# Transformer stack with gated FFNs, mLSTM mixer, sparse attention and convolution

A Trainium2 kernel in raw Bass, and a series of changes to it. Each change is traced through the code, then its result is given.

The kernel sends 512 tokens of width 1024 through normalised gated FFNs, an attention and mLSTM mixer, top-128 sparse attention and a convolution layer. Weights stream by DMA into four RAW slots; ACT and a subtraction split each into a high part WH and a low part WL in three slots, and `fm` sums three partial products per block in PSUM. `Queues.put` appends an instruction to one engine's list, precedes it with semaphore waits for the tokens it is given, and returns a token holding the new count. Generators in `background` are advanced by `pump()`, so their instructions are interleaved with the projections' matmuls. Many SBUF tensors share bytes, and `q.now()` gives the current PE, ACT, DVE and Pool counts so that a reuse can wait for all earlier work.

## The inputs

The reference program's inputs, by name, type and shape:

~~~text
x: float32 [1, 512, 1024]
ffn1_pre_g: float32 [1, 1024]
ffn1_w_gate: float32 [1, 1024, 2816]
ffn1_w_up: float32 [1, 1024, 2816]
ffn1_w_down: float32 [1, 2816, 1024]
ffn1_post_g: float32 [1, 1024]
mix_pre_g: float32 [1, 1024]
w_in: float32 [1, 1024, 10760]
conv_w: float32 [1, 4, 2048]
conv_b: float32 [1, 2048]
mlstm_i_bias: float32 [1, 4]
mlstm_f_bias: float32 [1, 4]
mlstm_head_g: float32 [1, 1024]
w_att_branch: float32 [1, 512, 1024]
w_mlstm_branch: float32 [1, 1024, 1024]
w_out: float32 [1, 1024, 1024]
mix_post_g: float32 [1, 1024]
ffn2_pre_g: float32 [1, 1024]
ffn2_w_gate: float32 [1, 1024, 2816]
ffn2_w_up: float32 [1, 1024, 2816]
ffn2_w_down: float32 [1, 2816, 1024]
ffn2_post_g: float32 [1, 1024]
c_2: float32 [1, 1024]
positions_2: int32 [1, 512]
ada_w_2: float32 [2, 1024, 6144]
ada_b_2: float32 [2, 6144]
norm1_g_2: float32 [2, 1024]
norm2_g_2: float32 [2, 1024]
attn_w_in_2: float32 [1, 1024, 2120]
attn_q_norm_g_2: float32 [1, 64]
attn_k_norm_g_2: float32 [1, 64]
idx_k_ln_g_2: float32 [1, 64]
idx_k_ln_b_2: float32 [1, 64]
attn_w_out_2: float32 [1, 1024, 1024]
conv_w_in_2: float32 [1, 1024, 3072]
conv_w_2: float32 [1, 3, 1024]
conv_w_out_2: float32 [1, 1024, 1024]
ffn_w_gate_2: float32 [2, 1024, 2816]
ffn_w_up_2: float32 [2, 1024, 2816]
ffn_w_down_2: float32 [2, 2816, 1024]
~~~

## The kernel

This version passes the check below. Parts that the changes do not touch are left out, as marked.

~~~python
from contextlib import ExitStack
import numpy as np
import concourse.bass as bass
from concourse import mybir
F32 = mybir.dt.float32
F32R = mybir.dt.float32r
I32 = mybir.dt.int32
ALU = mybir.AluOpType
ACT = mybir.ActivationFunctionType
AX = mybir.AxisListType
P = 128
T = 512
D = 1024
DK = D // P
FF = 2816
FK = FF // P
EPS = 1e-6
NEG = -3.0e38
MASKED = -1.0e30
NRAW = 4
NSPL = 3
INV_2PI = 0.15915494309189535
PI_A = 6.28125
PI_B = 1.9350051879882812e-03
PI_C = 3.0199157663446332e-07
PI = 3.141592653589793
ROUND = 12582912.0
SIN_MAX = 3.1415925
C_ID, C_ONE, C_EPS, C_INVF, C_LOW, C_TRI, C_B64, C_R1, C_R2, C_SEL = (
    0, 128, 256, 257, 260, 388, 516, 644, 676, 804)
C_N = 1316
# ... lines 32 to 61 left out
    def __init__(self, aps):
        self.aps, self.free, self.n = list(aps), [None] * len(aps), 0
    def take(self):
        i = self.n % len(self.aps)
        self.n += 1
        return i, self.aps[i], self.free[i]
class Queues:
    def __init__(self, sems):
        self.sems = sems
        self.ops = {e: [] for e in ("pe", "act", "dve", "pool", "sp")}
        self.count = {s: 0 for s in sems}
        self.seen = {e: {} for e in self.ops}
    def put(self, eng, fn, a, k, w, sem, step):
        q, seen = self.ops[eng], self.seen[eng]
        for t in w:
            if t is not None and seen.get(t[0], 0) < t[1]:
                seen[t[0]] = t[1]
                q.append(("wait", self.sems[t[0]], t[1]))
        if sem is None:
            q.append(("op", fn, a, k, None, 0))
            return None
        self.count[sem] += step
        q.append(("op", fn, a, k, self.sems[sem], step))
        return (sem, self.count[sem])
    def now(self):
        return [(s, self.count[s]) for s in ("pe", "act", "dve", "pool")]
    def run(self, eng, e):
        for op in self.ops[eng]:
            if op[0] == "wait":
                e.wait_ge(op[1], op[2])
            else:
                ins = op[1](*op[2], **op[3])
                if op[4] is not None:
                    ins.then_inc(op[4], op[5])
class Split:
    def __init__(self, hi, lo):
        self.hi, self.lo, self.tok, self.hi_tok = hi, lo, {}, {}
def program(nc, q, mem, A, out, cst, cs_tab, fm_tab, plan):
    chunks = []
    V, S, G, PE, SP = nc.vector, nc.scalar, nc.gpsimd, nc.tensor, nc.sync
    def dve(fn, *a, w=(), **k):
        return q.put("dve", fn, a, k, w, "dve", 1)
    def act(fn, *a, w=(), **k):
        return q.put("act", fn, a, k, w, "act", 1)
    def pool(fn, *a, w=(), **k):
        return q.put("pool", fn, a, k, w, "pool", 1)
    def mm(o, l, r, start, stop, w=(), done=False):
        return q.put("pe", PE.matmul, (o, l, r), dict(start=start, stop=stop), w, "pe" if done else None, 1)
    def tr(o, i, ident, w=(), done=False):
        return q.put("pe", PE.transpose, (o, i, ident), {}, w, "pe" if done else None, 1)
    def load(o, i, sem, w=(), eng="sp"):
        fn = SP.dma_start if eng == "sp" else G.dma_start
        return q.put(eng, fn, (o, i), {}, w, sem, 16)
    C = mem["C"]
    ident, ones = C[:, C_ID:C_ID + P], C[:, C_ONE:C_ONE + P]
    eps = C[:, C_EPS:C_EPS + 1]
    X, HH, HL, F16 = mem["X"], mem["HH"], mem["HL"], mem["F16"]
    TS = mem["TS"]
    PS = mem["PS"]
    VT, MOD, SM = mem["VT"], mem["MOD"], mem["SM"]
    bfree = [None] * 8
    def bank(b):
        return PS[:, b, :]
    st = dict(use=0, dma=0, spl=0, hold=False)
    raw_tok, spl_tok, pe_done = {}, {}, {}
    RAW, WH, WL = mem["RAW"], mem["WH"], mem["WL"]
    def issue_dma(j):
        pieces, nk = plan[j]
        r = j % NRAW
        for c0, ap in pieces:
            n = ap.shape[1]
            tok = load(RAW[:, r, 0:nk, c0:c0 + n], ap.rearrange("(k p) n -> p k n", p=P), f"raw{r}",
                       w=[spl_tok.get(j - NRAW)])
        raw_tok[j] = tok
    def issue_split(j):
        pieces, nk = plan[j]
        r, s = j % NRAW, j % NSPL
        wd = max(c0 + ap.shape[1] for c0, ap in pieces)
        prev = pe_done.get(j - NSPL)
        t = act(S.activation, WH[:, s, 0:nk, 0:wd], RAW[:, r, 0:nk, 0:wd], ACT.Copy, w=[raw_tok[j], prev])
        spl_tok[j] = dve(V.tensor_tensor, WL[:, s, 0:nk, 0:wd], RAW[:, r, 0:nk, 0:wd],
                         WH[:, s, 0:nk, 0:wd].bitcast(F32), ALU.subtract, w=[t, raw_tok[j], prev])
    def advance(i):
        while True:
            j = st["dma"]
            if j < len(plan) and j <= i + NRAW and (j < NRAW or j - NRAW in spl_tok):
                issue_dma(j)
                st["dma"] += 1
                continue
            j = st["spl"]
            if not st["hold"] and j < st["dma"] and j < i + NSPL and (j < NSPL or j - NSPL in pe_done):
                issue_split(j)
                st["spl"] += 1
                continue
            break
    def use(pieces, nk):
        i = st["use"]
        st["use"] += 1
        chunks.append((pieces, nk))
        if plan is None:
            return i, WH[:, 0], WL[:, 0], None
        advance(i)
        s = i % NSPL
        return i, WH[:, s], WL[:, s], spl_tok[i]
    def wslice(w, r0, nk, c0, n):
        return [(0, w[r0:r0 + nk * P, c0:c0 + n])]
    background = []
    def pump():
        for g in list(background):
            try:
                next(g)
            except StopIteration:
                background.remove(g)
    def drain():
        while background:
            pump()
    busy = [False] * 8
    def grab(pool_):
        while True:
            for b in pool_:
                if not busy[b]:
                    busy[b] = True
                    pool_.remove(b)
                    pool_.append(b)
                    return b
            yield
    def release(b, t):
        bfree[b] = t
        busy[b] = False
    def fm(pieces, nk, x, kt0, b, first=True, last=True, n=P):
        i, wh, wl, wt = use(pieces, nk)
        o = PS[0:n, b, :]
        for k in range(nk):
            kk = kt0 + k
            w = [wt, x.tok.get(kk)] + ([bfree[b]] if first and k == 0 else [])
            end = last and k == nk - 1
            mm(o, wh[:, k, 0:n], x.hi[:, kk, :], first and k == 0, False, w=w)
            mm(o, wh[:, k, 0:n], x.lo[:, kk, :], False, False)
            t = mm(o, wl[:, k, 0:n], x.hi[:, kk, :], False, end, done=k == nk - 1)
            if k == nk - 1:
                pe_done[i] = t
            if k % 2:
                pump()
        ada_step()
        return t
    def fm_head(chs, x, each=None, after=None):
        used = [use(pieces, DK) for pieces, _ in chs]
        for k in range(DK):
            if each:
                each(k)
            for (_, b), (i, wh, wl, wt) in zip(chs, used):
                w = [wt, x.hi_tok.get(k)] + ([bfree[b]] if k == 0 else [])
                mm(bank(b), wh[:, k, :], x.hi[:, k, :], k == 0, False, w=w)
                mm(bank(b), wl[:, k, :], x.hi[:, k, :], False, False)
            toks = []
            for (_, b), (i, wh, wl, wt) in zip(chs, used):
                t = mm(bank(b), wh[:, k, :], x.lo[:, k, :], False, k == DK - 1, w=[x.tok.get(k)], done=k == DK - 1)
                toks.append(t)
                if k == DK - 1:
                    pe_done[i] = t
            if after:
                after(k)
        for _ in chs:
            ada_step()
        if plan is not None:
            advance(st["use"])
        return toks
# ... lines 229 to 240 left out
    XR, VS = mem["XR"], mem["VS"]
    def rows(ap):
        if len(ap.shape) == 2:
            return ap.rearrange("a (r c) -> (a r) c", c=P)
        return ap.rearrange("a j (r c) -> (a j r) c", c=P)
# ... lines 246 to 253 left out
    col, n_all, sizes, t_vs = {}, 0, [], [None] * 4
    def load_stage(g, eng):
        nonlocal n_all
        r = 0
# ... lines 258 to 273 left out
    IB, FB = mem["IB"], mem["FB"]
# ... lines 275 to 277 left out
    def vec(name, k=0):
        c = col[name] + k
        return VT[:, c:c + 1]
# ... lines 281 to 284 left out
    CA, ADA, ASUM = mem["CA"], mem["ADA"], mem["ASUM"]
    ada = dict(n=0, sum=None, read=None, ca=None, mod=None)
    ada_in, ada_done = {}, {}
    def ada_load(m):
        if m < 192:
            c, k = (m // 8) % 12, m % 8
            ada_in[m] = load(ADA[:, m % 2, :], A["ada_w_2"][m // 96][k * P:(k + 1) * P, c * 512:(c + 1) * 512],
                             f"ada{m % 2}", w=[ada_done.get(m - 2)])
    def ada_step():
        m = ada["n"]
        if m > 192:
            return
        if m and m % 8 == 0:
            if busy[6]:
                return
            for j in range(4):
                t = mm(PS[:, 6, j:j + 1], ASUM[:, j * P:(j + 1) * P], ones[:, 0:1], True, True,
                       w=[ada["sum"], bfree[6]], done=j == 3)
            ada["read"] = t
            a = m // 2 - 4
            c = col["ada_b_2"] + a
            ada["mod"] = bfree[6] = dve(V.tensor_tensor, MOD[:, a:a + 4], PS[:, 6, 0:4], VT[:, c:c + 4], ALU.add, w=[t])
        if m < 192:
            k = m % 8
            w = [ada_in[m], ada["ca"], ada["read"], ada["sum"]]
            if k == 0:
                t = pool(G.tensor_scalar, ASUM[:, :], ADA[:, m % 2, :], CA[:, 0:1], None, ALU.mult, w=w)
            else:
                src = ADA[:, m % 2, :]
                t = pool(G.tensor_scalar, src, src, CA[:, k:k + 1], None, ALU.mult, w=w)
                t = pool(G.tensor_tensor, ASUM[:, :], ASUM[:, :], src, ALU.add, w=[t])
            ada["sum"] = ada_done[m] = t
            ada_load(m + 2)
        ada["n"] += 1
# ... lines 319 to 325 left out
    RB, CB = 4, 5
    def sqrt_table():
        ss["pre"] = act(S.activation, RC[:, 4:5], eps, ACT.Sqrt, w=[t_c, ss["pre"]])
    def sumsq(src, w):
        if ss["n"] == 0:
            t0 = act(S.activation, acc, src, ACT.Square, w=list(w) + [ss["free"]])
            ss["tok"] = t0
            sqrt_table()
        else:
            i, ap, fr = sq.take()
            t0 = act(S.activation, ap, src, ACT.Square, w=list(w) + [fr])
            if ss["n"] == DK - 1:
                ss["last"] = i, ap, t0
            else:
                ss["tok"] = sq.free[i] = dve(V.tensor_tensor, acc, acc, ap, ALU.add, w=[t0, ss["tok"]])
        ss["n"] += 1
        return t0
    def column_sums(src, first, last, w):
        for tb in range(4):
            t = q.put("pe", PE.matmul, (PS[:, CB, tb:tb + 1], src[:, tb * P:(tb + 1) * P], ones[:, 0:1]),
                      dict(start=first and tb == 0, stop=last, skip_group_check=True),
                      list(w) + ([bfree[CB]] if first else []), "pe" if tb == 3 else None, 1)
        return t
# ... lines 349 to 367 left out
    def rstd_bank(t):
        return mm(bank(RB), ones, diag, True, True, w=[t, bfree[RB]], done=True)
    def finish_rstd():
        return rstd_bank(rstd_rows())
    H = Split(HH, HL)
    def normed(t_r, gain, shift=None, t_g=None):
        def each(k):
            i, ap, fr = nt.take()
            t = dve(V.scalar_tensor_tensor, ap, X[:, k, :], gain(k), bank(RB), ALU.mult, ALU.mult, w=[t_r, t_g, x_tok[k], fr])
            bfree[RB] = t
            if shift is None:
                t2 = act(S.activation, HH[:, k, :], ap, ACT.Copy, w=[t])
            else:
                t2 = act(S.activation, HH[:, k, :], ap, ACT.Identity, bias=shift(k), w=[t])
            H.hi_tok[k] = t2
            hi = HH[:, k, :].bitcast(F32)
            if k % 2:
                if shift is not None:
                    t2 = act(S.activation, ap, ap, ACT.Identity, bias=shift(k), w=[t2])
                t3 = pool(G.tensor_tensor, HL[:, k, :], ap, hi, ALU.subtract, w=[t2, t])
            elif shift is None:
                t3 = dve(V.tensor_tensor, HL[:, k, :], ap, hi, ALU.subtract, w=[t2, t])
            else:
                t3 = dve(V.scalar_tensor_tensor, HL[:, k, :], ap, shift(k), hi, ALU.add, ALU.subtract, w=[t2, t])
            nt.free[i] = t3
            H.tok[k] = t3
        return each
    def scaled(k, src, w, gain):
        t = H.hi_tok[k] = act(S.activation, HH[:, k, :], src, ACT.Copy, scale=gain(k), w=w)
        t = H.tok[k] = dve(V.scalar_tensor_tensor, HL[:, k, :], src, gain(k), HH[:, k, :].bitcast(F32),
                           ALU.mult, ALU.subtract, w=[t] + list(w))
        return t
    def split_to(x, k, src, w, cols=slice(0, T)):
        hi, lo = x.hi[:, k, cols], x.lo[:, k, cols]
        t = act(S.activation, hi, src, ACT.Copy, w=w)
        t = dve(V.tensor_tensor, lo, src, hi.bitcast(F32), ALU.subtract, w=[t] + list(w))
        x.tok[k] = t
        return t
    HG = mem["HG"]
    def turn_vectors(g):
        c0, n = sizes[g]
        t = tr(PS[:, 7, c0:c0 + n], VS[0:n, g, :], C[0:n, C_ID:C_ID + n], w=[t_vs[g], t_c, bfree[7]], done=True)
        bfree[7] = dve(V.tensor_copy, VT[:, c0:c0 + n], PS[:, 7, c0:c0 + n], w=[t])
        return bfree[7]
    def turn_x(k):
        b = 1 + k % 4
        for tb in range(4):
            t = tr(PS[:, b, tb * P:(tb + 1) * P], XR[:, tb, k * P:(k + 1) * P], ident,
                   w=[t_x, t_c, bfree[b]], done=tb == 3)
        x_tok[k] = t
# ... lines 418 to 425 left out
    def first_tile(k):
        if k == 4 and plan is not None:
            st["hold"] = False
            advance(0)
        b = 1 + k % 4
# ... lines 431 to 433 left out
    def first_sums(k):
        square_sum(k)
        if k < 4:
            turn_x(k + 4)
    def square_sum(k):
        i, ap, fr = sq.take()
        t = act(S.activation, ap, X[:, k, :], ACT.Square, w=[x_tok[k], fr])
        ss["sums"] = sq.free[i] = column_sums(ap, k == 0, k == DK - 1, [t])
    U = Split(mem["UH"], mem["UL"])
    silu_r = Ring([TS[:, 0, :], TS[:, 1, :]])
    prod_r = Ring([TS[:, 2, :], TS[:, 3, :]])
    RS = TS[:, 8, :]
    def ffn_up(wg, wu, each, after=None, heads=2, scale=False, between=None):
        t = {}
        before = q.now()
        order = [(n, w) for n in range(FK) for w in range(2)]
        def chunk(n, w):
            return wslice((wg, wu)[w], 0, DK, n * P, P), (2 * n) % 4 + w
        for key, tok in zip(order, fm_head([chunk(*o) for o in order[:heads]], H, each, after)):
            t[key] = tok
        if scale:
# ... lines 455 to 458 left out
            tr_ = rstd_bank(tr_)
            t_rs = bfree[RB] = act(S.activation, RS, bank(RB), ACT.Copy, w=[tr_] + before)
        for i in range(2):
            silu_r.free[i], prod_r.free[i] = nt.free[i], nt.free[2 + i]
        for n in range(FK):
            for w in range(2):
                if (n, w) not in t:
                    c, b = chunk(n, w)
                    t[n, w] = fm(c, DK, H, 0, b)
            bg, bu = (2 * n) % 4, (2 * n) % 4 + 1
            i, s_ap, fr = silu_r.take()
            if scale:
                ts_ = bfree[bg] = dve(V.tensor_tensor, s_ap, bank(bg), RS, ALU.mult, w=[t[n, 0], fr, t_rs] + before)
                ts_ = act(S.activation, s_ap, s_ap, ACT.Silu, w=[ts_])
            else:
                ts_ = bfree[bg] = act(S.activation, s_ap, bank(bg), ACT.Silu, w=[t[n, 0], fr] + before)
            j, p_ap, fr = prod_r.take()
            if scale:
                tp = bfree[bu] = dve(V.tensor_tensor, p_ap, RS, bank(bu), ALU.mult, w=[t[n, 1], fr, t_rs])
                tp = dve(V.tensor_tensor, p_ap, p_ap, s_ap, ALU.mult, w=[ts_, tp])
            else:
                tp = bfree[bu] = dve(V.tensor_tensor, p_ap, s_ap, bank(bu), ALU.mult, w=[ts_, t[n, 1], fr])
            silu_r.free[i] = tp
            prod_r.free[j] = split_to(U, n, p_ap, [tp])
            if between and n == 1:
                between()
        for i in range(2):
            nt.free[i], nt.free[2 + i] = silu_r.free[i], prod_r.free[i]
    def ffn_down(wd, n, b):
        for c, nk in ((0, 8), (8, 8), (16, 6)):
            t = fm(wslice(wd, c * P, nk, n * P, P), nk, U, c, b, first=c == 0, last=c == 16)
        return t
    def keep_f(n, b, t, gain):
        t0 = act(S.activation, F16[:, n, :], bank(b), ACT.Copy, scale=gain(n), w=[t] + gk["hg"])
        bfree[b] = sumsq(bank(b), [t, t0])
    def residual_tile(t_r, k):
        i, ap, fr = nt.take()
        t = dve(V.tensor_tensor, ap, F16[:, k, :], bank(RB), ALU.mult, w=[t_r, fr])
        bfree[RB] = t
        e, fn = (pool, G.tensor_tensor) if k % 2 else (dve, V.tensor_tensor)
        nt.free[i] = x_tok[k] = e(fn, X[:, k, :], X[:, k, :], ap, ALU.add, w=[t])
    def ffn_first(each, after, heads, wg, wu, wd, post, between=None):
        ffn_up(wg, wu, each, after, heads, True, between)
        for n in range(DK):
            keep_f(n, n % 4, ffn_down(wd, n, n % 4), lambda k: HG[:, post + k:post + k + 1])
    def later_vectors():
        for g in range(1, 4):
            t = turn_vectors(g)
        gk["hg"] = []
        for j, name in enumerate(("ffn1_post_g", "ffn2_post_g")):
            gk["hg"].append(dve(V.tensor_scalar, HG[:, 8 * j:8 * j + 8], VT[:, col[name]:col[name] + 8], 0.5, None,
                                ALU.mult, w=[t]))
    gk = {}
# ... lines 512 to 517 left out
    CS1, FMT = mem["CS1"], mem["FMT"]
    before = q.now()
    t_cs = load(CS1[0:32, :], cs_tab, "cs", w=before, eng="pool")
    t_fm = load(FMT[:, :], fm_tab, "fm", w=before, eng="pool")
    w_in = A["w_in"][0]
    SETS = mem["SETS"]
    set_free = [[], []]
    AT, ML, MG = Split(mem["ATH"], mem["ATL"]), Split(mem["MLH"], mem["MLL"]), Split(mem["MGH"], mem["MGL"])
    lb = Ring([0, 1])
    def lbank():
        return lb.take()[1]
    XB = [5, 6]
# ... lines 530 to 554 left out
    MX, EM = TS[0:4, 7, :], TS[0:4, 8, :]
    AVT = mem["AVT"]
# ... lines 557 to 560 left out
    for e in ("pe", "act", "dve", "pool"):
        q.ops[e].append(("wait", q.sems["c2"], t_c2[1]))
    background.append(gates())
    pump()
# ... lines 565 to 576 left out
    def to_tokens(dst, t, tok, key):
        b = yield from grab(XB)
        for tb in range(4):
            t2 = tr(PS[:, b, tb * P:(tb + 1) * P], dst[:, tb * P:(tb + 1) * P], ident, w=[t, bfree[b]], done=tb == 3)
        t2 = act(S.activation, dst, bank(b), ACT.Copy, w=[t2])
        release(b, t2)
        tok[key] = [t2]
# ... lines 584 to 595 left out
    def small():
        c = sm_n[0] % 32
        sm_n[0] += 1
        return SM[:, 2 * c:2 * c + 1]
    pt_r = Ring([TS[:, 3, :], TS[:, 4, :]])
    att = dict(s_free=[bfree[2], bfree[3], bfree[4]], p_free=None)
    SCALE = float(P) ** -0.5
    def attention(hd, s, tok):
# ... lines 604 to 606 left out
        for tb in range(4):
            W = (tb + 1) * P
# ... lines 609 to 746 left out
    for n in range(8):
# ... lines 748 to 750 left out
        (att_project if n < 4 else ml_project)(n % 4, n % 2, tok)
        drain()
    background.append(mlstm(3, 1, tok))
    wa, wm = A["w_att_branch"][0], A["w_mlstm_branch"][0]
    T1 = mem["T1"]
    before = q.now()
    gate_r = Ring([SETS[:, 0, 8, :], CS1[:, 0:T], CS1[:, T:2 * T]])
    t1_tok = []
    def gated_branch(n, gc, w, x, nk, b):
        t = fm(wslice(w_in, 0, DK, gc + n * P, P), DK, H, 0, b)
        i, ap, fr = gate_r.take()
        t = act(S.activation, ap, bank(b), ACT.Sigmoid, w=[t, fr] + before)
        bfree[b] = t
        b2 = lbank()
        t2 = fm(wslice(w, 0, nk, n * P, P), nk, x, 0, b2)
        return i, ap, t, b2, t2
    for n in range(DK):
        i, ap, t, b2, t2 = gated_branch(n, 8712, wa, AT, 4, lbank())
        t = dve(V.tensor_tensor, T1[:, n, :], ap, bank(b2), ALU.mult, w=[t, t2] + set_free[0] + before)
        gate_r.free[i] = bfree[b2] = t
        t1_tok.append(t)
    drain()
    before = q.now()
    gate_r = Ring([TS[:, i, :] for i in range(4)])
    for n in range(DK):
        i, ap, t, b2, t2 = gated_branch(n, 9736, wm, ML, 8, lbank())
# ... lines 777 to 781 left out
    for n in range(DK):
        keep_f(n, n % 4, fm(wslice(w_out, 0, DK, n * P, P), DK, MG, 0, n % 4), lambda k: vec("mix_post_g", k))
    nt.free[0:4] = gate_r.free
    t_r = finish_rstd()
    sqrt_table()
    def second_tile(k):
        residual_tile(t_r, k)
        scaled(k, X[:, k, :], [x_tok[k]], lambda j: vec("ffn2_pre_g", j))
# ... lines 790 to 794 left out
    def mods(l, j, t):
        o = 96 + 16 * l + 8 * j
        sh, gt = 48 * l + 24 * j, 48 * l + 24 * j + 16
        g0 = col[("norm1_g_2", "norm2_g_2")[j]] + 8 * l
        t = dve(V.scalar_tensor_tensor, MOD[:, o:o + 8], MOD[:, sh + 8:sh + 16], 1.0, VT[:, g0:g0 + 8],
                ALU.add, ALU.mult, w=[t])
        return (t, lambda k: MOD[:, o + k:o + k + 1], lambda k: MOD[:, sh + k:sh + k + 1],
                lambda k: MOD[:, gt + k:gt + k + 1])
    while ada["n"] <= 192:
        ada_step()
    t_mod = ada["mod"]
    t_g, gain, shift, gate = mods(0, 0, t_mod)
    t_r = finish_rstd()
    w_att = A["attn_w_in_2"][0]
    head_banks = [lbank(), lbank()]
    head_toks = fm_head(list(zip([[(0, w_att[:, 2048:2112]), (64, w_att[:, 2048:2112])],
                                  wslice(w_att, 0, DK, 1536, P)], head_banks)),
                        H, normed(t_r, gain, shift, t_g))
    CS2, POSI = mem["CS2"], mem["POSI"]
    before = q.now()
    t_pos = load(POSI[:, :], A["positions_2"][0:1, :].to_broadcast([P, T]), "pos", w=before, eng="pool")
    pf, ang, kr, tmp = (TS[:, i, :] for i in range(4))
    cosT, sinT = CS2[:, 0, :], CS2[:, 1, :]
    t = dve(V.tensor_copy, pf, POSI[:, :], w=[t_pos] + before)
    t_pf = t
    t = dve(V.tensor_scalar, ang, pf, C[:, C_INVF:C_INVF + 1], None, ALU.mult, w=[t])
    t = dve(V.tensor_scalar, kr, ang, INV_2PI, ROUND, ALU.mult, ALU.add, w=[t])
    t = dve(V.tensor_scalar, kr, kr, ROUND, None, ALU.subtract, w=[t])
    for p in (PI_A, PI_B, PI_C):
        t = dve(V.scalar_tensor_tensor, ang, kr, -p, ang, ALU.mult, ALU.add, w=[t])
    t1 = dve(V.tensor_scalar, sinT, ang, SIN_MAX, -SIN_MAX, ALU.min, ALU.max, w=[t])
    t2 = dve(V.tensor_scalar, ang, ang, PI / 2, None, ALU.add, w=[t1])
    t2 = dve(V.tensor_scalar, tmp, ang, PI, -2.0 * PI, ALU.is_gt, ALU.mult, w=[t2])
# ... lines 828 to 830 left out
    t_cs2 = act(S.activation, cosT, cosT, ACT.Sin, w=[t2])
    nt.free[0:4] = [t2] * 4
    QT, KD, VV, QI, KI = mem["QT"], mem["KD"], mem["VV"], mem["QI"], mem["KI"]
    MASK, WI, SCW = mem["MASK"], mem["WI"], mem["SCW"]
    O = Split(mem["OH"], mem["OL"])
    B64 = C[:, C_B64:C_B64 + P]
    before = q.now()
    xr = Ring([TS[:, 0, :], TS[:, 1, :], ADA[:, 0, :], ADA[:, 1, :]])
    s2r = Ring([TS[:, 2, :], TS[:, 7, :], ASUM[:, :]])
    rr = Ring([TS[:, 3, :], TS[:, 4, :]])
    t_ki, t_qi, t_q, t_k, t_vv = {}, {}, {}, {}, {}
    def rope(x_ap, i, t_x_, dst, toks, key):
        b = yield from grab(XB)
        t = mm(bank(b), C[:, C_R2:C_R2 + P], x_ap, True, True, w=[t_x_, bfree[b]], done=True)
        j, ap, fr = rr.take()
        t2 = dve(V.tensor_tensor, ap, bank(b), sinT, ALU.mult, w=[t, fr, t_cs2])
        release(b, t2)
        t3 = dve(V.tensor_tensor, dst, x_ap, cosT, ALU.mult, w=[t, t_x_, t_cs2] + before)
        t3 = dve(V.tensor_tensor, dst, dst, ap, ALU.add, w=[t3, t2])
        rr.free[j] = xr.free[i] = t3
        xr_busy[i] = False
        toks[key] = t3
    xr_busy = [False] * 4
    def take_x():
        while xr_busy[xr.n % 4]:
            pump()
        i, x, fr = xr.take()
        xr_busy[i] = True
        return i, x, fr
    def project(c0, scale=1.0, head=None):
        if head is None:
            b = lbank()
            t = fm(wslice(w_att, 0, DK, c0, P), DK, H, 0, b)
        else:
            b, t = head_banks[head], head_toks[head]
        i, x, fr = take_x()
        t2 = act(S.activation, x, bank(b), ACT.Copy, scale=scale, w=[t, fr] + before)
        bfree[b] = t2
        return i, x, b, t, t2
    def index_key(i, x, t):
        xbk = yield from grab(XB)
        t2 = mm(bank(xbk), B64, x, True, True, w=[t, bfree[xbk]], done=True)
        t = dve(V.scalar_tensor_tensor, x, bank(xbk), -1.0 / 64.0, x, ALU.mult, ALU.add, w=[t2, t])
        release(xbk, t)
        j, s2, fr = s2r.take()
        t2 = act(S.activation, s2, x, ACT.Square, w=[t, fr] + before)
        yield
        xbk = yield from grab(XB)
        t2 = mm(bank(xbk), B64, s2, True, True, w=[t2, bfree[xbk]], done=True)
        t2 = act(S.activation, s2, bank(xbk), ACT.Sqrt, bias=eps, scale=1.0 / 64.0, w=[t2])
        release(xbk, t2)
        t2 = dve(V.reciprocal, s2, s2, w=[t2])
        t = dve(V.tensor_tensor, x, x, s2, ALU.mult, w=[t, t2])
        s2r.free[j] = t
        t = dve(V.tensor_scalar, x, x, vec("idx_k_ln_g_2"), vec("idx_k_ln_b_2"), ALU.mult, ALU.add, w=[t])
        for _ in range(5):
            yield
        yield from rope(x, i, t, KI[:, :], t_ki, 0)
    i, x, b, _, t = project(2048, head=0)
    background.append(index_key(i, x, t))
    for c in range(4):
        i, x, b, _, t = project(1536 + c * P, head=1 if c == 0 else None)
        background.append(rope(x, i, t, QI[:, c, :], t_qi, c))
        if c == 1:
            b = lbank()
            t = tm(wslice(w_att, 0, DK, 2112, 8), H, b, 8)
            t_wi = dve(V.tensor_scalar, WI[:, :], PS[:, b, 0:32], float(8 ** -0.5 * 64 ** -0.5), None, ALU.mult, w=[t] + before)
            bfree[b] = t_wi
    t_mask = [None] * 4
    tri = C[:, C_TRI:C_TRI + P]
    rel = Ring([TS[:, 5, :], TS[:, 6, :]])
    sring = Ring([2, 3, 4])
    M8 = mem["M8"]
    GT, EQ = TS[:, 8, :], SCW[:, 2, :]
    def indexer():
        while len(t_qi) < 4 or len(t_ki) < 1:
            yield
        t_mask[0] = dve(V.tensor_scalar, MASK[:, 0, 0:P], tri, MASKED, None, ALU.max, w=before)
        for tb in range(1, 4):
            W = (tb + 1) * P
            ts = slice(tb * P, (tb + 1) * P)
            sc, wk = SCW[:, 0, 0:W], SCW[:, 1, 0:W]
            for h in range(8):
                b = sring.take()[1]
                r = slice(64 * (h % 2), 64 * (h % 2) + 64)
                t = mm(PS[:, b, 0:W], QI[r, h // 2, ts], KI[r, 0:W], True, True, w=[t_qi[h // 2], t_ki[0], bfree[b]], done=True)
                wi = WI[:, tb * 8 + h:tb * 8 + h + 1]
                if h == 0:
                    ta = dve(V.tensor_scalar, sc, PS[:, b, 0:W], 0.0, wi, ALU.max, ALU.mult, w=[t, t_wi] + before)
                    bfree[b] = ta
                else:
                    j, ap, fr = rel.take()
                    t = act(S.activation, ap[:, 0:W], PS[:, b, 0:W], ACT.Relu, w=[t, fr] + before)
                    bfree[b] = t
                    ta = dve(V.scalar_tensor_tensor, sc, ap[:, 0:W], wi, sc, ALU.mult, ALU.add, w=[t, ta])
                    rel.free[j] = ta
                yield
            ta = dve(V.tensor_tensor, sc[:, W - P:W], sc[:, W - P:W], tri, ALU.add, w=[ta])
            src = sc
            for n in range(16):
                ta = dve(V.max, M8[:, :], src, w=[ta])
                if n < 15:
                    ta = dve(V.match_replace, wk, M8[:, :], src, -3.4e38, w=[ta])
                    src = wk
                if n % 2:
                    yield
            cnt, need = small(), small()
            thr = M8[:, 7:8]
            gt, eq, pf_ = GT[:, 0:W], EQ[:, 0:W], wk
            ta = dve(V.tensor_scalar, gt, sc, thr, None, ALU.is_gt, ALU.add, accum_out=cnt, w=[ta] + before)
            tn_ = dve(V.tensor_scalar, need, cnt, -1.0, 128.0, ALU.mult, ALU.add, w=[ta])
            te_ = dve(V.tensor_scalar, eq, sc, thr, None, ALU.is_equal, w=[ta])
            te_ = dve(V.tensor_tensor_scan, pf_, eq, eq, 0.0, ALU.add, ALU.bypass, w=[te_])
            te_ = dve(V.scalar_tensor_tensor, eq, pf_, need, eq, ALU.is_le, ALU.mult, w=[te_, tn_])
            te_ = dve(V.tensor_tensor, gt, gt, eq, ALU.add, w=[te_])
            t_mask[tb] = dve(V.tensor_scalar, MASK[:, tb, 0:W], gt, -1.0, -MASKED, ALU.add, ALU.mult, w=[te_])
            yield
    background.append(indexer())
    def q_tile(c, i, x, t, j, s2, t2):
        for tb in range(4):
            o = tb * 16 + 2 * c
            t2 = mm(PS[:, 7, o:o + 2], s2[:, tb * P:(tb + 1) * P], B64[:, 0:P:64], True, True, w=[t2, bfree[7]], done=tb == 3)
        s2r.free[j] = t_rq[0] = t2
        yield from rope(x, i, t, QT[:, c, :], t_q, c)
    def k_tile(c, i, x, t, j, s2, t2):
        xbk = yield from grab(XB)
        t2 = mm(bank(xbk), B64, s2, True, True, w=[t2, bfree[xbk]], done=True)
        t2 = act(S.activation, s2, bank(xbk), ACT.Sqrt, bias=eps, scale=1.0 / 64.0, w=[t2])
        release(xbk, t2)
        t2 = dve(V.reciprocal, s2, s2, w=[t2])
# ... lines 961 to 966 left out
        for j in range(2):
            src = kt[64 * j:64 * j + 64, :]
            act(S.activation, KD[0:64, 2 * c + j, :], src, ACT.Copy, w=[tk[0]])
            t_k[2 * c + j] = act(S.activation, KD[64:128, 2 * c + j, :], src, ACT.Copy, w=[tk[0]])
    def v_tile(c, x, i, t):
        b = yield from grab(XB)
        for tb in range(4):
            t2 = tr(PS[:, b, tb * P:(tb + 1) * P], x[:, tb * P:(tb + 1) * P], ident, w=[t, bfree[b]], done=tb == 3)
        t2 = act(S.activation, VV[:, :, c * P:(c + 1) * P], bank(b).rearrange("p (t n) -> p t n", t=4), ACT.Copy, w=[t2] + before)
        release(b, t2)
        xr.free[i] = t2
        xr_busy[i] = False
        t_vv[c] = t2
    t_rq = [None]
    for c in range(2):
        i, x, b, t, t2 = project(1280 + c * P)
        background.append(v_tile(c, x, i, t2))
    for fn, n, c0, gname in ((k_tile, 2, 1024, "attn_k_norm_g_2"), (q_tile, 8, 0, "attn_q_norm_g_2")):
        for c in range(n):
            i, x, b, t, t2 = project(c0 + c * P, vec(gname))
            j, s2, fr = s2r.take()
            t3 = act(S.activation, s2, bank(b), ACT.Square, w=[t, t2, fr] + before)
            bfree[b] = t3
            background.append(fn(c, i, x, t2, j, s2, t3))
    drain()
    RQ = mem["RQ"]
    t = act(S.activation, RQ[:, :], PS[:, 7, 0:64], ACT.Sqrt, bias=eps, scale=1.0 / 64.0, w=[t_rq[0]])
    bfree[7] = t
    t = dve(V.reciprocal, RQ[:, :], RQ[:, :], w=[t])
    t_rqs = dve(V.tensor_scalar, RQ[:, :], RQ[:, :], 0.125, None, ALU.mult, w=[t])
    pr_r = Ring([TS[:, i, :] for i in range(4, 9)])
    PT = TS[:, 0:4, :].rearrange("p s (a b t) -> p s a b t", a=2, b=2)
    before = q.now()
    def probs(tb, g, i4):
        h = 4 * g + i4
        W = (tb + 1) * P
        r = slice(64 * (h % 2), 64 * (h % 2) + 64)
        b = sring.take()[1]
        t = mm(PS[:, b, 0:W], QT[r, h // 2, tb * P:(tb + 1) * P], KD[r, g, 0:W], True, True,
               w=[t_q[h // 2], t_k[g], bfree[b]], done=True)
        j, ap, fr = pr_r.take()
        pr = ap[:, 0:W]
        c = tb * 16 + h
        t = dve(V.scalar_tensor_tensor, pr, PS[:, b, 0:W], RQ[:, c:c + 1], MASK[:, tb, 0:W], ALU.mult, ALU.add,
                w=[t, fr, t_mask[tb], t_rqs] + before)
        bfree[b] = t
        mx, l = small(), small()
        t = dve(V.tensor_reduce, mx, pr, AX.X, ALU.max, negate=True, w=[t])
        t = act(S.activation, pr, pr, ACT.Exp, bias=mx, accum_out=l, w=[t])
        t = dve(V.reciprocal, l, l, w=[t])
        t = dve(V.tensor_scalar, pr, pr, l, None, ALU.mult, w=[t])
        return j, ap, t
    def turned(tb, g, i4, j, ap, t, pt_free):
        b = xb2.take()[1]
        for sb in range(tb + 1):
            t2 = tr(PS[:, b, sb * P:(sb + 1) * P], ap[:, sb * P:(sb + 1) * P], ident, w=[t, bfree[b]], done=sb == tb)
        pr_r.free[j] = t2
        t2 = act(S.activation, PT[:, 0:tb + 1, i4 % 2, i4 // 2, :],
                 PS[:, b, 0:(tb + 1) * P].rearrange("p (s t) -> p s t", t=P), ACT.Copy, w=[t2, pt_free])
        bfree[b] = t2
        return t2
    def values(tb, g, t):
        for par in range(2):
            for sb in range(tb + 1):
                t2 = mm(PS[64 * par:64 * par + 64, 7, 0:256], VV[:, sb, g * 64:(g + 1) * 64],
                        PT[:, sb, par, :, :].rearrange("p b t -> p (b t)"), sb == 0, sb == tb,
                        w=[t, t_vv[g // 2], bfree[7]], done=par == 1 and sb == tb)
        t = t2
        for i2 in range(2):
            t = split_to(O, 2 * g + i2, PS[:, 7, i2 * P:(i2 + 1) * P], [t2, t], cols=slice(tb * P, (tb + 1) * P))
        bfree[7] = t
        return t2
    xb2 = Ring([5, 6])
    items = [(tb, g, i4) for tb in range(4) for g in range(4) for i4 in range(4)]
    ready, pt_free, pending = {}, before[0], None
    AHEAD = 3
    for n in range(len(items) + AHEAD + 1):
        m = n - AHEAD
        if pending is not None:
            pt_free = values(*pending)
            pending = None
        if 0 <= m < len(items):
            t = turned(*items[m], *ready.pop(m), pt_free)
            if items[m][2] == 3:
                pending = (items[m][0], items[m][1], t)
        if n < len(items):
            ready[n] = probs(*items[n])
    def gated(n, b, t, gate_):
        x_tok[n] = dve(V.scalar_tensor_tensor, X[:, n, :], bank(b), gate_(n), X[:, n, :], ALU.mult, ALU.add, w=[t, x_tok[n]])
        bfree[b] = x_tok[n]
        sumsq(X[:, n, :], [x_tok[n]])
    nt.free[0:4] = [pt_free] * 4
    for n in range(DK):
        gated(n, n % 4, fm(wslice(A["attn_w_out_2"][0], 0, DK, n * P, P), DK, O, 0, n % 4), gate)
    def ffn_second(l):
        t_g, gain, shift, gate = mods(l, 1, t_mod)
        ffn_up(A["ffn_w_gate_2"][l], A["ffn_w_up_2"][l], normed(finish_rstd(), gain, shift, t_g))
        for n in range(DK):
            t = ffn_down(A["ffn_w_down_2"][l], n, n % 4)
            gated(n, n % 4, t, gate)
    ffn_second(0)
    t_g, gain, shift, gate = mods(1, 0, t_mod)
    t_r = finish_rstd()
    CV = Split(mem["CVH"], mem["CVL"])
    wc = A["conv_w_in_2"][0]
    def three(n):
        return [wslice(wc, 0, DK, j * D + n * P, P) for j in (1, 2, 0)]
    head_toks = fm_head(list(zip(three(0)[:2], (0, 1))), H, normed(t_r, gain, shift, t_g))
    head_toks.append(fm(three(0)[2], DK, H, 0, 2))
    before = q.now()
    zr = Ring([TS[:, 0, :], TS[:, 1, :]])
    yr = Ring([TS[:, 2, :], TS[:, 3, :]])
    for n in range(DK):
        bs = [0, 1, 2] if n % 2 == 0 else [3, 6, 7]
        tt = head_toks if n == 0 else [fm(c, DK, H, 0, b) for c, b in zip(three(n), bs)]
        i, z, fr = zr.take()
        t = act(S.activation, z, bank(bs[0]), ACT.Copy, w=[tt[0], fr] + before)
        bfree[bs[0]] = t
        t = dve(V.tensor_tensor, z, z, bank(bs[1]), ALU.mult, w=[t, tt[1]])
# ... lines 1086 to 1094 left out
        yr.free[j] = split_to(CV, n, y, [t])
    nt.free[0:4] = [yr.free[(DK - 1) % 2]] * 4
    for n in range(DK):
        gated(n, n % 4, fm(wslice(A["conv_w_out_2"][0], 0, DK, n * P, P), DK, CV, 0, n % 4), gate)
    ffn_second(1)
    OUT = mem["OUT"]
    before = q.now()
    for tb in range(4):
        for half in range(2):
# ... lines 1104 to 1108 left out
            bfree[b] = t
        t_out = load(out[0, tb * P:(tb + 1) * P, :], OUT[:, tb, :], "out", w=[t])
    q.ops["sp"].append(("wait", q.sems["out"], t_out[1]))
    return chunks
def build(nc, A, out, cst, cs_tab, fm_tab):
    with ExitStack() as ctx:
        base = 16512
        top = [base]
        def at(name, shape, dt, off):
            return nc.alloc_sbuf_tensor_at(name, shape, dt, offset=off)
        def new(name, shape, dt=F32):
            n = 4
            for s in shape[1:]:
                n *= s
            off = top[0]
            top[0] += (n + 31) // 32 * 32
            return at(name, shape, dt, off)
        mem = {}
        mem["X"] = new("X", [P, DK, T])
        ho = top[0]
        mem["HH"] = new("HH", [P, DK, T], F32R)
        mem["HL"] = new("HL", [P, DK, T], F32R)
        mem["F16"] = at("F16", [P, DK, T], F32, ho)
        uo = top[0]
        mem["UH"] = new("UH", [P, FK, T], F32R)
        mem["UL"] = new("UL", [P, FK, T], F32R)
        def over(name, shape, dt, off):
            mem[name] = at(name, shape, dt, uo + off)
        over("XR", [P, 4, D], F32, 0)
        over("VS", [P, 4, P], F32, 16384)
        over("ATH", [P, 4, T], F32R, 0)
        over("ATL", [P, 4, T], F32R, 8192)
        over("MLH", [P, 8, T], F32R, 16384)
        over("MLL", [P, 8, T], F32R, 32768)
        over("SETS", [P, 2, 9, T], F32, 49152)
        over("FMT", [P, 3 * T], F32, 16384)
# ... lines 1145 to 1159 left out
        over("SCW", [P, 3, T], F32, 55424)
        over("CS2", [P, 2, T], F32, 84096)
        over("POSI", [P, T], I32, 0)
        over("CVH", [P, 8, T], F32R, 0)
        over("CVL", [P, 8, T], F32R, 16384)
        over("OUT", [P, 4, D], F32, 0)
        mem["RAW"] = new("RAW", [P, NRAW, DK, P])
        mem["WH"] = new("WH", [P, NSPL, DK, P], F32R)
        mem["WL"] = new("WL", [P, NSPL, DK, P], F32R)
        mem["C"] = new("C", [P, C_N])
        mem["TS"] = new("TS", [P, 9, T])
# ... lines 1171 to 1182 left out
        mem["PS"] = ctx.enter_context(nc.psum_tensor("PS", [P, 8, 512], F32))
        names = ["pe", "act", "dve", "pool", "c", "c2", "x", "vs0", "vs1", "vs2", "vs3", "ib", "cs", "fm", "pos", "out", "ada0", "ada1"] + [f"raw{i}" for i in range(NRAW)]
        sems = {n: ctx.enter_context(nc.semaphore(f"s_{n}")) for n in names}
        plan = program(nc, Queues(sems), mem, A, out, cst, cs_tab, fm_tab, None)
# ... lines 1187 to 1190 left out
        def _(e):
            q.run("sp", e)
        @block.gpsimd
        def _(e):
            q.run("pool", e)
        @block.scalar
        def _(e):
            q.run("act", e)
        @block.vector
        def _(e):
            q.run("dve", e)
        @block.tensor
        def _(e):
            q.run("pe", e)
_INS = ['x', 'ffn1_pre_g', 'ffn1_w_gate', 'ffn1_w_up', 'ffn1_w_down', 'ffn1_post_g', 'mix_pre_g', 'w_in', 'conv_w',
# ... lines 1206 to 1210 left out
def kernel(**inputs):
# ... lines 1212 to 1215 left out
    for name in _INS:
        a = np.ascontiguousarray(inputs[name])
        arrays[f"in_{name}"] = a
        args[name] = nc.dram_tensor(f"in_{name}", a.shape, mybir.dt.from_np(a.dtype), kind="ExternalInput").ap()
    cst, cs_tab, fm_tab = constants()
    extra = []
    for name, a in (("const_tab", cst), ("const_rot", cs_tab), ("const_band", fm_tab)):
        arrays[name] = a
        extra.append(nc.dram_tensor(name, a.shape, F32, kind="ExternalInput").ap())
    out = nc.dram_tensor("out_x", (1, T, D), F32, kind="ExternalOutput").ap()
# ... lines 1226 to 1229 left out
~~~

## The check

Each version is built for the chip and then run in the instruction-level simulator with its race detector on. The run must end, and the outputs must be finite and agree with the reference within bounds. A version can fail by a data race (a PSUM bank conflict among them), a semaphore race, a deadlock, NaN or inf, wrong values, a read of memory that it has not written, or a refusal by the build. The simulator fills memory that was never written with NaN and refuses most reads of bytes that still belong to an earlier tile.

## Change 1, to the kernel above

~~~diff
--- before.py
+++ after.py
@@ -804,15 +804,16 @@
         ada_step()
     t_mod = ada["mod"]
     t_g, gain, shift, gate = mods(0, 0, t_mod)
+    POSI = mem["POSI"]
+    t_pos = load(POSI[:, :], A["positions_2"][0:1, :].to_broadcast([P, T]), "pos", w=q.now(), eng="pool")
     t_r = finish_rstd()
     w_att = A["attn_w_in_2"][0]
     head_banks = [lbank(), lbank()]
     head_toks = fm_head(list(zip([[(0, w_att[:, 2048:2112]), (64, w_att[:, 2048:2112])],
                                   wslice(w_att, 0, DK, 1536, P)], head_banks)),
                         H, normed(t_r, gain, shift, t_g))
-    CS2, POSI = mem["CS2"], mem["POSI"]
+    CS2 = mem["CS2"]
     before = q.now()
-    t_pos = load(POSI[:, :], A["positions_2"][0:1, :].to_broadcast([P, T]), "pos", w=before, eng="pool")
     pf, ang, kr, tmp = (TS[:, i, :] for i in range(4))
     cosT, sinT = CS2[:, 0, :], CS2[:, 1, :]
     t = dve(V.tensor_copy, pf, POSI[:, :], w=[t_pos] + before)
~~~

The POSI load is issued before finish_rstd and the attention head's fm_head, waiting on q.now() at that point, instead of after them. Two things are to be checked: whether every earlier access to the bytes under POSI is covered by the counts that q.now() returns at the new place, and whether nothing emitted between the load and the tensor_copy into pf writes those bytes.

`POSI` is `[P, T]` I32 at offset 0 of the U area, bytes 0 to 2047 of each partition, the bytes of `UH[:, 0, :]`. `split_to` writes U with an ACT copy that increments `act`, and `ffn_down` reads it by matmul; the last matmul of every `fm` has `done` set and increments `pe`. The Trainium skill's TensorE page says matmuls complete in program order, so that count covers the matmuls without an increment too. The last `ffn_down` is put before `q.now()`, and every count it returns belongs to an instruction already put, so the Pool queue's waits cover these accesses and can be met.

Between the load and the copy into `pf`, `rstd_bank` writes PSUM bank 4. `normed` writes `HH` and `HL`, which lie below `uo`, and `nt` slots, whose free tokens `ffn_up` exchanges with the `TS` rings. `advance` writes `RAW`, `WH` and `WL`, allocated above `UL`. `ada_step` returns at once, because its loop left `ada["n"]` at 193. None of these touches offsets 0 to 2047, and the copy waits for `t_pos`.

Verdict: it passes the check.

Result: the version passed the check.

## Change 2, on top of change 1

~~~diff
--- before.py
+++ after.py
@@ -480,7 +480,7 @@
                 tp = bfree[bu] = dve(V.tensor_tensor, p_ap, s_ap, bank(bu), ALU.mult, w=[ts_, t[n, 1], fr])
             silu_r.free[i] = tp
             prod_r.free[j] = split_to(U, n, p_ap, [tp])
-            if between and n == 1:
+            if between and n == 3:
                 between()
         for i in range(2):
             nt.free[i], nt.free[2 + i] = silu_r.free[i], prod_r.free[i]
@@ -887,6 +887,7 @@
         for _ in range(5):
             yield
         yield from rope(x, i, t, KI[:, :], t_ki, 0)
+    st["pool"] = True
     i, x, b, _, t = project(2048, head=0)
     background.append(index_key(i, x, t))
     for c in range(4):
@@ -946,7 +947,8 @@
             te_ = dve(V.tensor_tensor, gt, gt, eq, ALU.add, w=[te_])
             t_mask[tb] = dve(V.tensor_scalar, MASK[:, tb, 0:W], gt, -1.0, -MASKED, ALU.add, ALU.mult, w=[te_])
             yield
-    background.append(indexer())
+    ix = indexer()
+    background.append(ix)
     def q_tile(c, i, x, t, j, s2, t2):
         for tb in range(4):
             o = tb * 16 + 2 * c
@@ -989,14 +991,17 @@
             t3 = act(S.activation, s2, bank(b), ACT.Square, w=[t, t2, fr] + before)
             bfree[b] = t3
             background.append(fn(c, i, x, t2, j, s2, t3))
-    drain()
+    while [g for g in background if g is not ix]:
+        pump()
+    st["pool"] = False
     RQ = mem["RQ"]
     t = act(S.activation, RQ[:, :], PS[:, 7, 0:64], ACT.Sqrt, bias=eps, scale=1.0 / 64.0, w=[t_rq[0]])
     bfree[7] = t
     t = dve(V.reciprocal, RQ[:, :], RQ[:, :], w=[t])
     t_rqs = dve(V.tensor_scalar, RQ[:, :], RQ[:, :], 0.125, None, ALU.mult, w=[t])
-    pr_r = Ring([TS[:, i, :] for i in range(4, 9)])
-    PT = TS[:, 0:4, :].rearrange("p s (a b t) -> p s a b t", a=2, b=2)
+    pr_r = Ring([mem["F17"][:, i, :] for i in range(8)])
+    PT = [F16[:, 4 * i:4 * i + 4, :].rearrange("p s (a b t) -> p s a b t", a=2, b=2) for i in range(2)]
+    pt_free = [None, None]
     before = q.now()
     def probs(tb, g, i4):
         h = 4 * g + i4
@@ -1015,48 +1020,50 @@
         t = dve(V.tensor_reduce, mx, pr, AX.X, ALU.max, negate=True, w=[t])
         t = act(S.activation, pr, pr, ACT.Exp, bias=mx, accum_out=l, w=[t])
         t = dve(V.reciprocal, l, l, w=[t])
-        t = dve(V.tensor_scalar, pr, pr, l, None, ALU.mult, w=[t])
+        t = pool(G.tensor_scalar, pr, pr, l, None, ALU.mult, w=[t])
         return j, ap, t
-    def turned(tb, g, i4, j, ap, t, pt_free):
+    def turned(tb, g, i4, j, ap, t):
         b = xb2.take()[1]
         for sb in range(tb + 1):
             t2 = tr(PS[:, b, sb * P:(sb + 1) * P], ap[:, sb * P:(sb + 1) * P], ident, w=[t, bfree[b]], done=sb == tb)
         pr_r.free[j] = t2
-        t2 = act(S.activation, PT[:, 0:tb + 1, i4 % 2, i4 // 2, :],
-                 PS[:, b, 0:(tb + 1) * P].rearrange("p (s t) -> p s t", t=P), ACT.Copy, w=[t2, pt_free])
+        t2 = act(S.activation, PT[g % 2][:, 0:tb + 1, i4 % 2, i4 // 2, :],
+                 PS[:, b, 0:(tb + 1) * P].rearrange("p (s t) -> p s t", t=P), ACT.Copy, w=[t2, pt_free[g % 2]] + before)
         bfree[b] = t2
         return t2
     def values(tb, g, t):
         for par in range(2):
             for sb in range(tb + 1):
                 t2 = mm(PS[64 * par:64 * par + 64, 7, 0:256], VV[:, sb, g * 64:(g + 1) * 64],
-                        PT[:, sb, par, :, :].rearrange("p b t -> p (b t)"), sb == 0, sb == tb,
+                        PT[g % 2][:, sb, par, :, :].rearrange("p b t -> p (b t)"), sb == 0, sb == tb,
                         w=[t, t_vv[g // 2], bfree[7]], done=par == 1 and sb == tb)
         t = t2
         for i2 in range(2):
             t = split_to(O, 2 * g + i2, PS[:, 7, i2 * P:(i2 + 1) * P], [t2, t], cols=slice(tb * P, (tb + 1) * P))
         bfree[7] = t
-        return t2
+        pt_free[g % 2] = t2
     xb2 = Ring([5, 6])
     items = [(tb, g, i4) for tb in range(4) for g in range(4) for i4 in range(4)]
-    ready, pt_free, pending = {}, before[0], None
-    AHEAD = 3
-    for n in range(len(items) + AHEAD + 1):
+    ready, pending = {}, []
+    AHEAD, LATE = 5, 3
+    for n in range(len(items) + AHEAD + LATE + 1):
         m = n - AHEAD
-        if pending is not None:
-            pt_free = values(*pending)
-            pending = None
+        if pending and pending[0][0] <= n:
+            values(*pending.pop(0)[1])
         if 0 <= m < len(items):
-            t = turned(*items[m], *ready.pop(m), pt_free)
+            t = turned(*items[m], *ready.pop(m))
             if items[m][2] == 3:
-                pending = (items[m][0], items[m][1], t)
+                pending.append((n + LATE, (items[m][0], items[m][1], t)))
         if n < len(items):
+            while t_mask[items[n][0]] is None:
+                pump()
             ready[n] = probs(*items[n])
+        pump()
     def gated(n, b, t, gate_):
         x_tok[n] = dve(V.scalar_tensor_tensor, X[:, n, :], bank(b), gate_(n), X[:, n, :], ALU.mult, ALU.add, w=[t, x_tok[n]])
         bfree[b] = x_tok[n]
         sumsq(X[:, n, :], [x_tok[n]])
-    nt.free[0:4] = [pt_free] * 4
+    nt.free[0:4] = [t_mask[3]] * 4
     for n in range(DK):
         gated(n, n % 4, fm(wslice(A["attn_w_out_2"][0], 0, DK, n * P, P), DK, O, 0, n % 4), gate)
     def ffn_second(l):
@@ -1130,6 +1137,7 @@
         mem["HH"] = new("HH", [P, DK, T], F32R)
         mem["HL"] = new("HL", [P, DK, T], F32R)
         mem["F16"] = at("F16", [P, DK, T], F32, ho)
+        mem["F17"] = at("F17", [P, DK, T], F32, ho + 4 * DK * T)
         uo = top[0]
         mem["UH"] = new("UH", [P, FK, T], F32R)
         mem["UL"] = new("UL", [P, FK, T], F32R)
~~~

Attention starts while indexer may still run, probs and PT move into F17 and F16, a normalising multiply moves to Pool, lookahead deepens, and between runs at n == 3. Two things are to be checked: whether all reads of HH and HL end before F16 and F17 are written, and whether each t_mask entry is set and waited on before probs reads MASK.

`F16` starts at `ho` and spans 8 × 512 × 4 = 16384 bytes, exactly `HH`; `F17` starts 16384 bytes later and covers `HL`. The last readers of `H` are the twelve V, K and Q projections, all put before `before = q.now()`. The first write of a probability row in `probs` and the ACT write of `PT` in `turned` both add `before`, whose `pe` count follows those matmuls. `indexer`, the one generator left, reads `QI` and `KI`. A row slot returns after 8 items and is transposed after 5. A `PT` half is refilled 5 items after its last write, and `values` runs after 3. Both free tokens exist in time.

`while t_mask[items[n][0]] is None` pumps `indexer` until the entry holds a token. `probs` passes that token, so DVE waits for the MASK write.

`between` at n == 3 follows eight chunks, each with one `ada_step` call. The first read of `VT` there is the ninth call, and the `HG` multiplies have already made DVE wait for the last `VT` copy.

Verdict: it passes the check.

Result: the version passed the check.

## Change 3, on top of change 2

~~~diff
--- before.py
+++ after.py
@@ -122,7 +122,7 @@
     bfree = [None] * 8
     def bank(b):
         return PS[:, b, :]
-    st = dict(use=0, dma=0, spl=0, hold=False)
+    st = dict(use=0, dma=0, spl=0, hold=False, pool=False)
     raw_tok, spl_tok, pe_done = {}, {}, {}
     RAW, WH, WL = mem["RAW"], mem["WH"], mem["WL"]
     def issue_dma(j):
@@ -139,7 +139,8 @@
         wd = max(c0 + ap.shape[1] for c0, ap in pieces)
         prev = pe_done.get(j - NSPL)
         t = act(S.activation, WH[:, s, 0:nk, 0:wd], RAW[:, r, 0:nk, 0:wd], ACT.Copy, w=[raw_tok[j], prev])
-        spl_tok[j] = dve(V.tensor_tensor, WL[:, s, 0:nk, 0:wd], RAW[:, r, 0:nk, 0:wd],
+        e, fn = (pool, G.tensor_tensor) if st["pool"] else (dve, V.tensor_tensor)
+        spl_tok[j] = e(fn, WL[:, s, 0:nk, 0:wd], RAW[:, r, 0:nk, 0:wd],
                          WH[:, s, 0:nk, 0:wd].bitcast(F32), ALU.subtract, w=[t, raw_tok[j], prev])
     def advance(i):
         while True:
@@ -480,7 +481,7 @@
                 tp = bfree[bu] = dve(V.tensor_tensor, p_ap, s_ap, bank(bu), ALU.mult, w=[ts_, t[n, 1], fr])
             silu_r.free[i] = tp
             prod_r.free[j] = split_to(U, n, p_ap, [tp])
-            if between and n == 3:
+            if between and n == 6:
                 between()
         for i in range(2):
             nt.free[i], nt.free[2 + i] = silu_r.free[i], prod_r.free[i]
~~~

The WL subtraction in issue_split goes to Pool while st["pool"] is True, and ffn_up calls between at n == 6 rather than n == 3. Two things are to be checked: whether the VT columns that later_vectors fills are written before any ada_step reads ada_b_2 from them, and whether spl_tok still orders WL and RAW reuse when its token is Pool's.

`ada_step` runs once per chunk: `fm` calls it at its end and `fm_head` calls it once for each head. `ffn_up` consumes two chunks for each n, so the eight chunks of n = 0 to 3 bring `ada["n"]` to 8. The call made by chunk (4, 0) then has m = 8. Bank 6 is not busy, so it puts four matmuls and a DVE add that reads `VT[:, c:c + 4]`, with a = 8 // 2 - 4 = 0 and c = `col["ada_b_2"]`. Its only wait is the PE token.

`later_vectors` is put after n == 6, when fourteen chunks have gone by. Its `turn_vectors` copies, which fill those `VT` columns, thus stand behind the add on the in-order DVE queue. The add reads columns that nothing has written; a chip would add leftover bytes into `MOD[:, 0:4]`.

At the second place, `spl_tok[j]` carries its own semaphore name and count. The Pool subtraction waits for the ACT copy, the RAW load and the slot's earlier matmuls, so this order holds.

Verdict: it reads memory that it has not written, or goes out of bounds.

Result: the version read memory that it had not written, or went out of bounds.

~~~text
RuntimeError: Attempt to read data for sbuf tensor VT_93 (id: 50) accessed memory that's uninitialized
~~~

## Change 4, to the kernel above

~~~diff
--- before.py
+++ after.py
@@ -945,7 +945,8 @@
             te_ = dve(V.tensor_tensor, gt, gt, eq, ALU.add, w=[te_])
             t_mask[tb] = dve(V.tensor_scalar, MASK[:, tb, 0:W], gt, -1.0, -MASKED, ALU.add, ALU.mult, w=[te_])
             yield
-    background.append(indexer())
+    ix = indexer()
+    background.append(ix)
     def q_tile(c, i, x, t, j, s2, t2):
         for tb in range(4):
             o = tb * 16 + 2 * c
@@ -988,7 +989,9 @@
             t3 = act(S.activation, s2, bank(b), ACT.Square, w=[t, t2, fr] + before)
             bfree[b] = t3
             background.append(fn(c, i, x, t2, j, s2, t3))
-    drain()
+    while [g for g in background if g is not ix]:
+        pump()
+    st["pool"] = False
     RQ = mem["RQ"]
     t = act(S.activation, RQ[:, :], PS[:, 7, 0:64], ACT.Sqrt, bias=eps, scale=1.0 / 64.0, w=[t_rq[0]])
     bfree[7] = t
~~~

The drain before attention becomes a loop that pumps until only indexer may remain in background, and st["pool"] is set to False. Two things are to be checked: whether every t_mask entry is set and its MASK block written before probs uses it, and whether indexer is done with its TS slices before pr_r and PT take them.

`indexer` yields 8 times for the heads, 8 times in the 16 maximum rounds and once after setting `t_mask[tb]`. Three blocks make 51, so `t_mask[3]` is set on its 51st pump. After it is appended, two V, two K and eight Q projections each run an `fm` that pumps at k = 1, 3, 5, 7, which gives 48 pumps. The last `q_tile` ends on the next one, since `rope` yields only in `grab` and the XB banks are free. The new loop stops at pump 49, with block 3 still in its maximum rounds.

The loop over `items` never pumps. At item 48 `probs` reads `MASK[:, 3, 0:512]` with `t_mask[3]` None; `put` skips a None token, and no write of that block stands earlier on any queue. The read meets bytes that MASK has not written, and a chip would use them as the mask.

As for TS, `rel` was finished at yield 42, while the `GT` write into `TS[:, 8]` for block 3 is put only when the output projection pumps, after the MASK read.

Verdict: it reads memory that it has not written, or goes out of bounds.

Result: the version read memory that it had not written, or went out of bounds.

~~~text
RuntimeError: Attempt to read data for sbuf tensor MASK_72 (id: 29) accessed memory that's potentially conflicting with
  - UL_54 (line 1121, 
~~~

## Change 5, on top of change 2

~~~diff
--- before.py
+++ after.py
@@ -122,7 +122,7 @@
     bfree = [None] * 8
     def bank(b):
         return PS[:, b, :]
-    st = dict(use=0, dma=0, spl=0, hold=False)
+    st = dict(use=0, dma=0, spl=0, hold=False, pool=False)
     raw_tok, spl_tok, pe_done = {}, {}, {}
     RAW, WH, WL = mem["RAW"], mem["WH"], mem["WL"]
     def issue_dma(j):
@@ -139,7 +139,8 @@
         wd = max(c0 + ap.shape[1] for c0, ap in pieces)
         prev = pe_done.get(j - NSPL)
         t = act(S.activation, WH[:, s, 0:nk, 0:wd], RAW[:, r, 0:nk, 0:wd], ACT.Copy, w=[raw_tok[j], prev])
-        spl_tok[j] = dve(V.tensor_tensor, WL[:, s, 0:nk, 0:wd], RAW[:, r, 0:nk, 0:wd],
+        e, fn = (pool, G.tensor_tensor) if st["pool"] else (dve, V.tensor_tensor)
+        spl_tok[j] = e(fn, WL[:, s, 0:nk, 0:wd], RAW[:, r, 0:nk, 0:wd],
                          WH[:, s, 0:nk, 0:wd].bitcast(F32), ALU.subtract, w=[t, raw_tok[j], prev])
     def advance(i):
         while True:
@@ -947,8 +948,7 @@
             te_ = dve(V.tensor_tensor, gt, gt, eq, ALU.add, w=[te_])
             t_mask[tb] = dve(V.tensor_scalar, MASK[:, tb, 0:W], gt, -1.0, -MASKED, ALU.add, ALU.mult, w=[te_])
             yield
-    ix = indexer()
-    background.append(ix)
+    background.append(indexer())
     def q_tile(c, i, x, t, j, s2, t2):
         for tb in range(4):
             o = tb * 16 + 2 * c
@@ -991,9 +991,7 @@
             t3 = act(S.activation, s2, bank(b), ACT.Square, w=[t, t2, fr] + before)
             bfree[b] = t3
             background.append(fn(c, i, x, t2, j, s2, t3))
-    while [g for g in background if g is not ix]:
-        pump()
-    st["pool"] = False
+    drain()
     RQ = mem["RQ"]
     t = act(S.activation, RQ[:, :], PS[:, 7, 0:64], ACT.Sqrt, bias=eps, scale=1.0 / 64.0, w=[t_rq[0]])
     bfree[7] = t
~~~

The full drain before attention returns, and the WL subtraction goes to Pool once st["pool"] is True, with the line that reset it removed. Two things are to be checked: whether the Pool tokens in spl_tok order WL and RAW reuse for every chunk through the end of the kernel, and whether drain leaves all t_mask entries set with no remaining use of ix.

`spl_tok[j]` is a semaphore name with a count, whichever engine made it, and `put` waits on that named semaphore. The Pool subtraction waits for the ACT copy into `WH`, for `raw_tok[j]`, and for `pe_done` of chunk j - 3, the last reader of that `WL` slot. `fm` and `fm_head` pass the token to PE, and `issue_dma` waits for `spl_tok` of chunk j - 4 before refilling a RAW slot. Since the subtraction waited for the ACT copy, its count covers both RAW readers. `advance` issues a split or load only once these earlier tokens exist, so no wait names a later instruction. With no line resetting the flag, the same rules hold to the last chunk. All three operands are in SBUF, which Pool can reach.

`drain()` pumps until `background` is empty, which requires `indexer` to return, and it returns after setting `t_mask[0]` to `t_mask[3]`. The `while` in the items loop then finds no None, and its pumps meet an empty list. All three lines that named `ix` are gone.

Verdict: it passes the check.

Result: the version passed the check.

## Change 6, on top of change 2

~~~diff
--- before.py
+++ after.py
@@ -122,7 +122,7 @@
     bfree = [None] * 8
     def bank(b):
         return PS[:, b, :]
-    st = dict(use=0, dma=0, spl=0, hold=False)
+    st = dict(use=0, dma=0, spl=0, hold=False, pool=False)
     raw_tok, spl_tok, pe_done = {}, {}, {}
     RAW, WH, WL = mem["RAW"], mem["WH"], mem["WL"]
     def issue_dma(j):
@@ -139,7 +139,8 @@
         wd = max(c0 + ap.shape[1] for c0, ap in pieces)
         prev = pe_done.get(j - NSPL)
         t = act(S.activation, WH[:, s, 0:nk, 0:wd], RAW[:, r, 0:nk, 0:wd], ACT.Copy, w=[raw_tok[j], prev])
-        spl_tok[j] = dve(V.tensor_tensor, WL[:, s, 0:nk, 0:wd], RAW[:, r, 0:nk, 0:wd],
+        e, fn = (pool, G.tensor_tensor) if st["pool"] else (dve, V.tensor_tensor)
+        spl_tok[j] = e(fn, WL[:, s, 0:nk, 0:wd], RAW[:, r, 0:nk, 0:wd],
                          WH[:, s, 0:nk, 0:wd].bitcast(F32), ALU.subtract, w=[t, raw_tok[j], prev])
     def advance(i):
         while True:
@@ -480,7 +481,7 @@
                 tp = bfree[bu] = dve(V.tensor_tensor, p_ap, s_ap, bank(bu), ALU.mult, w=[ts_, t[n, 1], fr])
             silu_r.free[i] = tp
             prod_r.free[j] = split_to(U, n, p_ap, [tp])
-            if between and n == 3:
+            if between and n == 1:
                 between()
         for i in range(2):
             nt.free[i], nt.free[2 + i] = silu_r.free[i], prod_r.free[i]
@@ -804,16 +805,15 @@
         ada_step()
     t_mod = ada["mod"]
     t_g, gain, shift, gate = mods(0, 0, t_mod)
-    POSI = mem["POSI"]
-    t_pos = load(POSI[:, :], A["positions_2"][0:1, :].to_broadcast([P, T]), "pos", w=q.now(), eng="pool")
     t_r = finish_rstd()
     w_att = A["attn_w_in_2"][0]
     head_banks = [lbank(), lbank()]
     head_toks = fm_head(list(zip([[(0, w_att[:, 2048:2112]), (64, w_att[:, 2048:2112])],
                                   wslice(w_att, 0, DK, 1536, P)], head_banks)),
                         H, normed(t_r, gain, shift, t_g))
-    CS2 = mem["CS2"]
+    CS2, POSI = mem["CS2"], mem["POSI"]
     before = q.now()
+    t_pos = load(POSI[:, :], A["positions_2"][0:1, :].to_broadcast([P, T]), "pos", w=before, eng="pool")
     pf, ang, kr, tmp = (TS[:, i, :] for i in range(4))
     cosT, sinT = CS2[:, 0, :], CS2[:, 1, :]
     t = dve(V.tensor_copy, pf, POSI[:, :], w=[t_pos] + before)
~~~

The WL subtraction goes to Pool while st["pool"] is True, between returns to n == 1, and the POSI load returns to after fm_head. Two things are to be checked: whether the Pool token in spl_tok orders each WL and RAW slot against its matmuls and reloads, and whether the POSI load waits for all earlier users of its bytes and precedes the copy into pf.

`spl_tok[j]` names its own semaphore and count, so chunks split by DVE and by Pool may alternate. The Pool subtraction waits for the ACT copy, the RAW load and `pe_done` of chunk j - 3, which used the same of the three `WL` slots. PE waits for the token before the matmuls, and the load of chunk j + 4 waits for it before refilling RAW. As the subtraction follows the ACT copy, one token covers both readers of RAW.

`POSI` covers bytes 0 to 2047 of the U area, last used there as `UH[:, 0, :]` by the matmuls of `ffn_down`. `before = q.now()` now follows `fm_head`, so its `pe` count lies behind them, and the Trainium skill's TensorE page has matmuls complete in program order. The load waits for `before`, and the copy into `pf` waits for `t_pos`.

`between` at n == 1 comes after four chunks and four `ada_step` calls. The ninth call is the first to read `VT`, and by then DVE has waited for the last `VT` copy in the `HG` multiplies.

Verdict: it passes the check.

Result: the version passed the check.
